# A change to a kernel

A Trainium2 kernel in raw Bass. Each change is traced through the code before it is run; then its result is given, and at the end why.

## The inputs

From the reference program:

~~~python
D_MODEL = 1024
BATCH = 1
SEQ = 512
DEPTH = 2
CHUNK = 64
Q_BLOCK = 128
EPS = 1e-6
MLA_HEADS = 6
MLA_Q_RANK = 256
MLA_KV_RANK = 128
MLA_NOPE = 64
MLA_ROPE = 32
MLA_V = 64
ROPE_THETA = 10000.0
DIFF_HEADS = 6
DIFF_QK = 32
DIFF_V = 2 * DIFF_QK
CH_HEADS = 4
CH_HD = 64
CH_LEFT = 8
CH_BAND = (CH_LEFT + 1) * CHUNK
REL_MAX = 256
N_REL = REL_MAX + CHUNK
MLA_WIDTH = MLA_HEADS * MLA_V
DIFF_WIDTH = DIFF_HEADS * DIFF_V
CH_WIDTH = CH_HEADS * CH_HD
MIX_WIDTH = MLA_WIDTH + DIFF_WIDTH + CH_WIDTH
IN_MLA = MLA_Q_RANK + MLA_KV_RANK + MLA_ROPE
IN_DIFF = 2 * DIFF_HEADS * 2 * DIFF_QK + DIFF_HEADS * DIFF_V
IN_CH = 3 * CH_WIDTH
IN_WIDTH = IN_MLA + IN_DIFF + IN_CH
D_FF = 2816
CONV_W = 3
HEAD_DIM = 64
ROT_DIM = HEAD_DIM // 4
ROPE_THETA_2 = 500000.0
A_Q_HEADS = 8
A_KV_HEADS = 2
A_WINDOW = 128
B_GROUPS = ((128, 1), (512, 4), (2048, 16))
N_B_GROUPS = 3
B_HEADS_PER_GROUP = 4
D_FF_2 = 4 * D_MODEL
PLE_DIM = 256
N_BRANCHES = 2
LN_EPS = 1e-5
B_W = B_HEADS * HEAD_DIM
def setup_inputs(seed=0):
    out = dict(first_inputs(seed))
    for name, value in second_inputs(seed + 1).items():
        if name != "x":
            out[name + "_2"] = value
    return out
def setup_inputs(seed=0):
    import zlib
    import numpy as np
    out = dict(_drawn_inputs(seed))
    spreads = {}
    factors = {'attn_norm': 3.848,
     'mla_q_norm': 8.0,
     'mla_kv_norm': 5.795,
     'diff_norm': 24.944,
     'mla_out_norm': 23.451,
     'chunk_out_norm': 26.044,
     'ffn_norm': 7.211,
     'ffn_conv_b': 6.729,
     'final_norm': 82.061,
     'b_gate_2': 114.825,
     'a_sink_2': 200.0,
     'b_ple_gate_2': 5.865}
    for name, (base, spread) in spreads.items():
        noise = np.random.default_rng([zlib.crc32(name.encode()), seed]).standard_normal(out[name].shape)
        drawn = base * np.exp(spread * noise) if base else spread * noise
        out[name] = __import__('jax').numpy.asarray(drawn.astype(out[name].dtype))
    for name, factor in factors.items():
        out[name] = (out[name] * factor).astype(out[name].dtype)
    return out
~~~

## The kernel

This version passes the check below. Parts that the changes do not touch are left out, as marked.

~~~python
import math
from contextlib import ExitStack
import numpy as np
import concourse.bass as bass
from concourse import mybir
F32 = mybir.dt.float32
F32R = mybir.dt.float32r
I32 = mybir.dt.int32
U8 = mybir.dt.uint8
ALU = mybir.AluOpType
ACT = mybir.ActivationFunctionType
AX = mybir.AxisListType
P = 128
S = 512
NTB = S // P
D = 1024
NC_ = D // P
L = 2
EPS, LN_EPS = 1e-6, 1e-5
NEG = -1e30
UNIT = 1024
RING = 4
MLA_H, MLA_NOPE, MLA_ROPE, MLA_V = 6, 64, 32, 64
MLA_QK = MLA_NOPE + MLA_ROPE
DIFF_H, DIFF_QK, DIFF_V = 6, 32, 64
CH_H, CH_HD, CHUNK, REL_MAX = 4, 64, 64, 256
FF1, FF1_C = 2816, 22
FF1_GROUPS = (8, 8, 6)
A_QH, A_KVH, HD = 8, 2, 64
B_G, B_HG = 3, 4
B_RES = (1, 4, 4)
B_DIL = (1, 4, 16)
FF2_GROUPS = 4
PLE = 256
ALPHA = (2 * L) ** 0.25
UNITS_1 = 4 + 6 + 4 + 6 + 2 + 1 + 8 + 2 * FF1_C + 8 * len(FF1_GROUPS)
UNITS_2 = 17 + 8 + 24 + 8 + 16 * FF2_GROUPS + 10
N_UNITS = L * (UNITS_1 + UNITS_2)
_COLS = [("attn_norm", 8, L), ("ffn_norm", 8, L), ("q_norm", 2, L), ("kv_norm", 1, L), ("mla_out", 3, L),
         ("diff_norm", 3, L), ("ch_out", 2, L), ("conv", 4 * 44, L), ("final", 8, 1), ("lam", 128, L),
         ("b_gate", 16, L), ("b_ple", 8, L), ("ln1_g", 8, L), ("ln1_b", 8, L), ("ln2_g", 8, L), ("ln2_b", 8, L),
         ("sink", 8, L)]
COL = {}
_at = 0
for _n, _w, _l in _COLS:
    for _i in range(_l):
        COL[_n, _i] = _at
        _at += _w
N_ALL = _at
N_COLS = COL["b_gate", 0]
K1 = dict(mask=0, ident=512, halves=640, ones=642, inv=643, sign=644, qs=645)
N_K1 = 648
K2 = dict(wa=0, w0=384, w1=768, w2=896, cos=1024, sin=1536, own=2048, avg=2560, eps=2561, avg0=2563)
N_K2 = 2564
ORDER_1 = ["cq0", "ck0", "cc0", "cc1", "cc2", "dq1", "stats", "dk1", "kr", "sp0", "sp1", "dq2", "dk2", "cq1", "ck1",
           "Q0", "K0", "Q1", "V0", "V1", "Q2", "Q3", "K1", "Q4", "Q5", "K2", "V2", "V3"]
FULL = ["cq0", "ck0", "cc0", "cc1", "cc2", "dq1", "dk1", "kr", "dq2", "dk2", "cq1", "ck1"]
ITEM_AT = {24: "Q0", 25: "K0", 26: "Q1", 27: "V0", 28: "V1", 29: "Q2", 30: "Q3", 31: "K1", 32: "Q4", 33: "Q5", 34: "K2",
           35: "V2", 36: "V3"}
TILES_1 = 4 + len(ORDER_1) + 8 + 2 * FF1_C + 8 * len(FF1_GROUPS)
def tile_1(l, name):
    return l * TILES_1 + 4 + ORDER_1.index(name)
def diff_slope(h):
    return float(np.float32(2.0) ** np.float32(-8.0 * (h + 1) / DIFF_H))
BANK = []
for _n, _ring in ([(4, (0, 1, 2, 3)), (len(ORDER_1), (2, 3)), (8 + 2 * FF1_C + 8 * len(FF1_GROUPS), (2, 3, 0, 1))] * L
                  + [(5, (0, 1, 2, 3)), (12 + 2 * NC_, (2, 3)), (2 * NC_ + 8 + 16 * FF2_GROUPS + 16, (0, 1, 2, 3))] * L):
    BANK += [_ring[_i % len(_ring)] for _i in range(_n)]
USE = [BANK[:_i].count(BANK[_i]) for _i in range(len(BANK))]
class Seq:
    def __init__(self):
        self.unit = self.tile = self.part = self.vgrp = self.chunk = self.val = self.sq = self.norm = 0
        self.s = self.task = self.o = self.x = self.rope = self.kcopy = self.bca = self.bcd = self.mu = 0
        self.sink = self.on = self.chunks = self.root = self.mean = self.back = self.sd = self.var = self.sums = self.aux = self.quarter = self.pair = self.ln = self.sig = 0
    def freed(self, bank):
        return BANK[:self.tile].count(bank)
def pieces(n_tiles, its):
    at = [k * its // (4 * n_tiles) for k in range(4 * n_tiles)]
    return [at.count(it) for it in range(its)], at[3::4]
class Task:
    def __init__(self, maps, n, kind, scale, vs, base, oc, qb, first, last, **more):
        self.maps, self.n, self.kind, self.scale, self.vs = maps, n, kind, scale, vs
        self.base, self.oc, self.qb, self.first, self.last = base, oc, qb, first, last
        self.more = more
def build(nc, xt, weights, cols, k1, k2, relb, pos_row, pos_col, pt, out):
    ctx = ExitStack()
    with ctx:
        sem = lambda n: ctx.enter_context(nc.semaphore(n))
        start = (nc.sbuf_base + 63) // 64 * 64
        size = 229344 - start
        ctx.enter_context(nc.sbuf_tensor("arena", [P, size], U8))
        top = [start]
        def take(nbytes):
            at = top[0]
            top[0] += (nbytes + 31) // 32 * 32
            assert top[0] <= start + size, (top[0], start + size)
            return at
        def place(name, shape, dtype, at):
            return nc.alloc_sbuf_tensor_at(name, shape, dtype, offset=at)
        KB2 = 2048
        x = place("x", [P, NC_, S], F32, take(8 * KB2))
        buf_at = [take(16 * KB2), take(16 * KB2)]
        hi = [place(f"hi{b}", [P, NC_, S], F32R, buf_at[b]) for b in range(2)]
        lo = [place(f"lo{b}", [P, NC_, S], F32R, buf_at[b] + 8 * KB2) for b in range(2)]
        raw = [place(f"w_raw{i}", [P, UNIT], F32, take(4096)) for i in range(RING)]
        whi = [place(f"w_hi{i}", [P, UNIT], F32R, take(4096)) for i in range(RING)]
        wlo = [place(f"w_lo{i}", [P, UNIT], F32R, take(4096)) for i in range(RING)]
        sq = [place(f"sq{i}", [P, S], F32, take(KB2)) for i in range(4)]
        rx = place("rx", [P, S], F32, take(KB2))
        tmp = [place(f"tmp{i}", [P, S], F32, take(KB2)) for i in range(3)]
        col_at = take(4 * N_COLS)
# ... lines 112 to 123 left out
        gate_s += [place(f"gate{i}", [P, S], F32, g2_at + i * KB2) for i in range(3)]
        assert g2_at + 3 * KB2 <= tab_at + 8192 + 5120 + 2 * KB2 and N_COLS >= S and K1["ident"] >= S
        own_at = top[0]
        own = start + size - own_at
        def carve(at, limit):
            pos = [at]
            def f(name, shape, dtype=F32):
                n = (4 * int(np.prod(shape[1:])) + 31) // 32 * 32
                t = place(name, shape, dtype, pos[0])
                pos[0] += n
                assert pos[0] <= limit, (name, pos[0], limit)
                return t
            return f
        O1 = carve(own_at, own_at + own)
        dq = [O1(f"dq{i}", [P, S]) for i in range(3)]
        dk = [O1(f"dk{i}", [P, S]) for i in range(3)]
        vd = O1("vd", [P, NTB, 384])
        vc = O1("vc", [P, NTB, 256])
        cm_at = own_at + 6 * KB2 + 4 * 4 * 640
# ... lines 143 to 160 left out
        EARLY = 25
# ... lines 162 to 185 left out
        ps = ctx.enter_context(nc.psum_tensor("ps", [P, 8, 512], F32))
        S_BANK, TO_BANK, C_BANK = (4, 5, 6), (7, 0, 1), (2, 3, 2, 3, 2, 4, 5, 6)
        MD_BANK, W_BANK, OT_BANK = 4, 5, (6, 7, 0, 1, 4, 6)
# ... lines 189 to 206 left out
        spare = small[0:1, 300:301]
        ident = kc1[:, K1["ident"]:K1["ident"] + P]
        ones = kc1[:, K1["ones"]:K1["ones"] + 1]
        halves = kc1[:, K1["halves"]:K1["halves"] + 2]
        one_avg = kc2[:, K2["avg"]:K2["avg"] + 1]
        avg = one_avg.to_broadcast([P, P])
        avg_first = kc2[:, K2["avg0"]:K2["avg0"] + 1].to_broadcast([P, P])
        eps_of = lambda k: kc2[0:1, K2["eps"] + k:K2["eps"] + k + 1]
        root_row = tmp[2][0:1, :]
        def pcol(name, layer, j):
            c = COL[name, layer] + j
            if c < N_COLS:
                return col[:, c:c + 1]
            c += N_K2 - N_COLS
            return kc2[:, c:c + 1]
# ... lines 222 to 224 left out
        w_used = sem("w_used")
        part_done = sem("part_done")
        d_free = [sem(f"d_free{i}") for i in range(4)]
        v_free = sem("v_free")
# ... lines 229 to 251 left out
        rs_ready = sem("rs_ready")
# ... lines 253 to 261 left out
        act_step = sem("act_step")
        tab_ready = sem("tab_ready")
        tab_act = sem("tab_act")
        rope_done = sem("rope_done")
# ... lines 266 to 287 left out
        def natural_out(l):
            own_square = sq[(NC_ + (2 * NC_ + 3) * l + 3) % 4][:, :].rearrange("p (q c) -> p q c", q=NTB)
            own_query = dq[0][:, :].rearrange("p (q c) -> p q c", q=NTB)
            return ([own_square, vd[:, :, 0:P], vd[:, :, P:2 * P]], [vd[:, :, 2 * P:3 * P], vm[:, :, 0:P], vm[:, :, P:2 * P]],
                    [own_query, vc[:, :, 0:P]])
        def tasks_1(b, l):
            d, c_, m_ = [], [], []
            dn, mn, cn = natural_out(l)
            for h in range(DIFF_H):
                for qb in range(NTB):
# ... lines 298 to 303 left out
                    after = [tile_1(l, f"dq{h // 2}"), tile_1(l, f"dk{h // 2}")] if h in (2, 4) and qb == 0 else []
                    d.append(Task(maps, n, "diff", diff_slope(h), [vd[:, kb, h * 64:h * 64 + 64] for kb in range(qb + 1)],
                                  0, None, qb, False, False, add=dist[:, off:off + n], after=after,
                                  out=dn[h // 2][:, qb, 64 * (h % 2):64 * (h % 2) + 64], ss=4 * h + qb))
# ... lines 308 to 331 left out
        def tasks_2(l):
            ts = []
            for h in range(A_QH):
                for qb in range(NTB):
# ... lines 336 to 339 left out
                    ts.append(Task([(stack[4 + h % 2][:, qb * P:(qb + 1) * P],
                                     stack[2 * kv][:, k0 * P:k1_ * P], stack[2 * kv + 1][:, k0 * P:k1_ * P])], n, "sink", HD ** -0.5, [v2[:, kb, kv * 64:kv * 64 + 64] for kb in range(k0, k1_)],
                                   0, None, qb, False, False, out=ao[h // 2][:, qb, 64 * (h % 2):64 * (h % 2) + 64], at=len(ts) + 1, stacked=48 * l + 5 + h,
                                   add=kc2[:, K2["wa"] + off:K2["wa"] + off + n], sink=pcol("sink", l, h)))
            for g in range(B_G):
                for h in range(B_HG):
                    for qb in range(NTB):
                        k0, k1_ = (max(qb - 1, 0), min(qb + 2, NTB)) if g == 0 else (qb, qb + 1)
                        n = P * (k1_ - k0)
                        off = P if g == 0 and qb == 0 else 0
                        at = K2[f"w{g}"] + off
                        c = 2 * g + h // 2
                        vo = 128 + 256 * g + 64 * h
# ... lines 353 to 359 left out
        def head_2(l, n):
            if n < A_QH:
                return [(aq[n // 2], stack[4 + n % 2], None)], slice(64 * (n % 2), 64 * (n % 2) + 64), L + 17 * l + 5, 48 * l + 5 + n
            m = n - A_QH
            c, p = m // 2, m % 2
            return ([(bq[c], stack[4 + p], None), (bk[c], stack[2 * p], stack[2 * p + 1])], slice(64 * p, 64 * p + 64),
                    L + 17 * l + 5 + 2 * (c + 1), 48 * l + 15 + 3 * m)
        def other(r):
            return slice(64 - r.start, 128 - r.start)
        TASKS = {("1", l): tasks_1(1 - l % 2, l) for l in range(L)}
# ... lines 370 to 378 left out
        def slots_1(l):
            a, b = in_buf[l], 1 - in_buf[l]
            return lambda i: (mk[b][2:6] + mq[b][2:4], mq[b][4:6]) if i < EARLY else (pr[a], pT[a])
        def slots_2(i):
            return pr2, pT2
        QUARTERS = {it: 2 for it in range(24)}
        AHEAD_1 = 1
        QUARTERS.update({0: 2 - AHEAD_1, 14: 4, 15: 0, 16: 0, 17: 4})
        FULL_END = [1, 3, 5, 7, 9, 11, 13, 14, 17, 19, 21, 23]
        CC_END = [FULL_END[FULL.index(f"cc{i}")] for i in range(3)]
        AT_STATS, AT_SPREAD, AT_KR = 12, 15, 20
        AT_FACTOR, AT_SCALE, N_TURN = 44, 46, 5
        SCALE_AT = [AT_SCALE + 2 * k for k in range(N_TURN)]
        AT_PAIR = 64
        N_ROPE, N_GATE, N_CHAIN, N_COMBINE = 12, 10, 3, 3
        FILL_KIND = [("R", "R", "G")[k % 3] for k in range(18)] + ["G"] * 4
        FILL, FILL_END = pieces(N_ROPE + N_GATE, len(TASKS["2", 0]))
# ... lines 396 to 408 left out
            def first_unit(s):
                sp.dma_start(raw[s][:, :], weights[s]).then_inc(w_loaded[s], 16)
            def first_x(c):
                sp.dma_start(x[:, c, :], xt[c * P:(c + 1) * P, :]).then_inc(x_in[c], 16)
# ... lines 413 to 428 left out
        def _(pool):
            def load_high(s, i, first=False):
                if not first:
                    pool.wait_ge(w_used, i * RING + (s + 1 - RING))
                pool.dma_start(whi[s][:, :], weights[i * RING + s]).then_inc(w_hi_in[s], 16)
            def low_half(s, i):
                pool.wait_ge(w_loaded[s], i * 16 + 16)
                pool.wait_ge(w_hi_in[s], i * 16 + 16)
                nc.gpsimd.tensor_tensor(wlo[s][:, :], raw[s][:, :], whi[s][:, :].bitcast(F32),
                                        ALU.subtract).then_inc(w_split, 1)
            for s in range(2):
                load_high(s, 0, True)
            for s in range(2):
                low_half(s, 0)
            for s in range(2, RING):
                load_high(s, 0, True)
            low_half(2, 0)
            with pool.Fori(1, N_UNITS // RING) as i:
# ... lines 447 to 453 left out
        def _(pe):
            q = Seq()
            def product(out_ap, w, xx, first, last, need):
                if need is not None:
                    pe.wait_ge(lo_ready, need)
                nc.tensor.matmul(out_ap, w[0], xx[0], start=first, stop=False)
                nc.tensor.matmul(out_ap, w[1], xx[0], start=False, stop=False)
                return nc.tensor.matmul(out_ap, w[0], xx[1], start=False, stop=last)
            def tile(slot, bank, off, step, m, src, kcs, need, wait_unit=None, wait_free=None):
                if wait_unit is not None:
                    pe.wait_ge(w_split, wait_unit)
                if wait_free is not None:
                    pe.wait_ge(d_free[bank], wait_free)
                for n, kc in enumerate(kcs):
                    w = slice(off + n * step, off + n * step + m)
                    last = product(ps[0:m, bank, :], (whi[slot][:, w], wlo[slot][:, w]),
                                   (src[0][:, kc, :], src[1][:, kc, :]), n == 0, n == len(kcs) - 1,
                                   None if need is None else need + n + 1)
                return last
            def dense(n, src, nk, need=None, lead=0):
                if need is not None and n > 1:
                    def here(j):
                        pe.wait_ge(w_split, q.unit + j + 1)
                        if USE[q.tile + j]:
                            pe.wait_ge(d_free[BANK[q.tile + j]], USE[q.tile + j])
                    def chunk_of(j, kc):
                        pe.wait_ge(lo_ready, need + kc + 1)
                        w, slot = slice(kc * P, (kc + 1) * P), (q.unit + j) % 4
                        last = product(ps[:, BANK[q.tile + j], :], (whi[slot][:, w], wlo[slot][:, w]),
                                       (src[0][:, kc, :], src[1][:, kc, :]), kc == 0, kc == nk - 1, None)
                        if kc == nk - 1:
                            last.then_inc(w_used, 1)
# ... lines 486 to 500 left out
                def four(i, js):
                    for j in js:
                        free = USE[t0 + j]
                        tile((u0 + j) % 4, BANK[t0 + j], 0, P, P, src, kcs, need, i * 4 + (u0 + j + 1),
                             (i + free) if t0 >= 4 else (free if free else None)).then_inc(w_used, 1)
# ... lines 506 to 514 left out
            def spread(bank, src_cols, rows=P):
                for tb in range(NTB):
                    a = src_cols(tb)
                    last = nc.tensor.matmul(ps[:, bank, tb * P:(tb + 1) * P], a, ident, start=True, stop=True)
                return last
            def wide(w):
                return lambda tb: rst[:, tb, w:w + 1].to_broadcast([P, P])
            def sums():
                for tb in range(NTB):
                    last = nc.tensor.matmul(ps[:, 4 + tb, 0:1], rx[:, tb * P:(tb + 1) * P], ones, start=True, stop=True)
                last.then_inc(sum_done, 1)
            def first_sums():
                bank = BANK[q.tile]
                pe.wait_ge(sq_used, q.sq)
                if USE[q.tile]:
                    pe.wait_ge(d_free[bank], USE[q.tile])
                for tb in range(NTB):
                    last = nc.tensor.matmul(ps[:, bank, tb:tb + 1], rx[:, tb * P:(tb + 1) * P], ones, start=True, stop=True)
                last.then_inc(sum_done, 1)
                q.tile += 1
            def first_spread():
                pe.wait_ge(rs_ready, q.norm + 1)
                if USE[q.tile]:
                    pe.wait_ge(d_free[BANK[q.tile]], USE[q.tile])
                spread(BANK[q.tile], wide(0)).then_inc(bc_ready, 1)
                q.tile += 1
                q.norm += 1
            def input_norm():
                if q.bca:
                    pe.wait_ge(r_ready, q.bca)
                q.sq += NC_
                pe.wait_ge(sq_used, q.sq)
                sums()
            def input_spread(copied=1):
                pe.wait_ge(rs_ready, q.norm + 1)
                spread(4, wide(0)).then_inc(bc_ready, 1)
                q.norm += 1
                q.bca += copied
            def all_read():
                for b in range(4):
                    pe.wait_ge(d_free[b], q.freed(b))
                pe.wait_ge(v_free, 4 * q.vgrp)
# ... lines 557 to 580 left out
            def natural(t, kc, tb):
                return t[:, kc, tb * P:(tb + 1) * P]
            def by4(t, kc, tb):
                return t[:, kc, tb:S:4]
            def quarters(n, src):
                for _ in range(n):
                    tile_part(q.unit % 4, BANK[q.tile], src, q.quarter % 4)
                    q.quarter += 1
            def tile_part(slot, bank, src, k):
                if k == 0:
                    pe.wait_ge(w_split, q.unit + 1)
                    pe.wait_ge(d_free[bank], USE[q.tile])
                for kc in (2 * k, 2 * k + 1):
                    w = slice(kc * P, (kc + 1) * P)
                    last = product(ps[:, bank, :], (whi[slot][:, w], wlo[slot][:, w]), (src[0][:, kc, :], src[1][:, kc, :]),
                                   kc == 0, kc == NC_ - 1, None)
                if k == 3:
                    last.then_inc(w_used, 1)
                    q.unit += 1
                    q.tile += 1
            def attention_1(ts, slots, fill):
                n = len(ts)
                on0 = q.on
                for it in range(-1, n + 3):
                    if it + 1 < n:
# ... lines 606 to 610 left out
                        for tile_n in t.more.get("after", ()):
                            pe.wait_ge(d_free[BANK[tile_n]], USE[tile_n] + 1)
                        for lq, rk in t.maps:
                            if q.s >= 3:
                                pe.wait_ge(s_free, q.s - 2)
                            nc.tensor.matmul(ps[:, S_BANK[q.s % 3], 0:t.n], lq, rk, start=True, stop=True).then_inc(s_done, 1)
                            q.s += 1
                    if it >= 0:
# ... lines 619 to 642 left out
            def turn_chunk(src, c, need):
                if c in (0, 1):
                    pe.wait_ge(d_free[C_BANK[c]], q.freed(C_BANK[c]))
                elif c < N_TURN:
                    pe.wait_ge(lo_ready, need + c - 1)
                else:
                    pe.wait_ge(on_ready, q.on)
                q.chunks += 1
                pe.wait_ge(on_scaled, q.chunks)
                for tb in range(NTB):
                    last = nc.tensor.transpose(ps[:, C_BANK[c], tb * P:(tb + 1) * P], src[:, tb, :], ident)
                last.then_inc(chunk_turned, 1)
            def attention(l, ts, slots, fill):
                n = len(ts)
                for it in range(-1, n + 3):
                    if it + 1 < n:
# ... lines 659 to 664 left out
                        s_ap = ps[:, S_BANK[q.s % 3], 0:t.n]
                        nc.tensor.matmul(s_ap, lq, kh, start=True, stop=False)
                        nc.tensor.matmul(s_ap, lq, kl, start=False, stop=True).then_inc(s_done, 1)
                        q.s += 1
                    if it >= 0:
# ... lines 670 to 704 left out
            def keep_busy(n, rows):
                for _ in range(n):
                    nc.tensor.matmul(ps[:, 2, :], ident, rows, start=True, stop=True)
            pe.wait_ge(par_in, 48)
            keep_busy(1, kc1[:, 0:S])
            for l in range(L):
                a, b = in_buf[l], 1 - in_buf[l]
                A, B = (hi[a], lo[a]), (hi[b], lo[b])
# ... lines 713 to 721 left out
                M = (mhi, mlo)
                def item(name):
                    kind, j = name[0], int(name[1])
                    unit = {"Q": j // 3, "K": 2, "V": 2}[kind]
                    slot, bank, free = (q.unit + unit) % 4, BANK[q.tile], USE[q.tile]
                    done = (w_used, 3) if name == "V3" else (part_done, 1)
                    if kind == "Q":
                        tile(slot, bank, j % 3 * P, 3 * P, P, M, [0, 1], mneed,
# ... lines 730 to 732 left out
                    else:
# ... lines 734 to 736 left out
                        product(ps[:, bank, 0:384], (mhi[:, 2, j * P:(j + 1) * P], mlo[:, 2, j * P:(j + 1) * P]),
                                (whi[slot][:, 384:768], wlo[slot][:, 384:768]), True, True, None).then_inc(*done)
                    q.tile += 1
                    if name == "V3":
                        q.unit += 3
                oneed = q.chunk
# ... lines 743 to 745 left out
                def fill(it):
# ... lines 747 to 758 left out
                    elif it == AT_SPREAD:
# ... lines 760 to 765 left out
                        q.tile += 2
                    elif it in ITEM_AT:
                        item(ITEM_AT[it])
                    elif it - 2 in SCALE_AT:
# ... lines 770 to 799 left out
            def embed(pneed, js):
                for j in js:
                    tile(q.unit % 4, BANK[q.tile], j * P, 4 * P, P, (phi, plo), (0, 1), pneed, q.unit + 1,
                         USE[q.tile]).then_inc(w_used if j == 3 else part_done, 1)
                    q.tile += 1
                q.unit += 1 if 3 in js else 0
# ... lines 806 to 826 left out
            pe.wait_ge(sq_ready, q.sq)
            nc.tensor.matmul(ps[0:1, 4, :], one_avg, sq[(q.sq - 1) % 4][:, :], start=False, stop=True).then_inc(sq_used, 1)
            factor_from_row()
            A, B = (hi[0], lo[0]), (hi[1], lo[1])
            M = (ohi, olo)
            def first_mean(t):
                pe.wait_ge(d_free[BANK[t]], USE[t] + 1)
                nc.tensor.matmul(shift_by, avg_first, x[:, 0, :], start=True, stop=True).then_inc(shift_ready, 1)
            def layer_norm(pneed=None):
                q.mu += NC_ - 2
# ... lines 837 to 842 left out
                pe.wait_ge(x_shifted, q.x)
                nc.tensor.matmul(mean_of, avg, x[:, NC_ - 1, :], start=False, stop=True).then_inc(mean_ready, 1)
                pe.wait_ge(sq_ready, q.sq)
                nc.tensor.matmul(ps[0:1, 4, :], one_avg, sq[(q.sq - 1) % 4][:, :], start=False, stop=True).then_inc(sq_used, 1)
                factor_from_row(pneed)
            for l in range(L):
# ... lines 849 to 927 left out
        def _(dve):
            q = Seq()
            V = nc.vector
            step = [0]
            def link(ins):
                step[0] += 1
                ins.then_inc(dve_step, 1)
                dve.wait_ge(dve_step, step[0])
            def tile_ready(last=True):
                if last:
                    dve.wait_ge(w_used, q.unit + 1)
                    q.unit += 1
                else:
                    dve.wait_ge(part_done, q.part + 1)
                    q.part += 1
            def free():
                b = d_free[BANK[q.tile]]
                q.tile += 1
                return b
            def low(src, dst, i):
                dve.wait_ge(hi_ready, q.chunk + 1)
                V.tensor_tensor(dst[1][:, i, :], src, dst[0][:, i, :].bitcast(F32), ALU.subtract).then_inc(lo_ready, 1)
                q.chunk += 1
            def produce(n, val, dst, at=0, where=None):
                where = where or (lambda i, k: tmp[k % 2][:, :])
                v0 = q.val
                for i in range(n + 1):
                    if i < n:
                        if i >= 2:
                            dve.wait_ge(lo_ready, q.chunk)
                        val(i, where(i, v0 + i)).then_inc(val_ready, 1)
                        q.val += 1
                    if i:
                        low(where(i - 1, v0 + i - 1), dst, at + i - 1)
            def add_square(c, n=NC_):
                q.sq += 1
                dve.wait_ge(sq_ready, q.sq)
                to, so_far = (rx[:, :] if n < NC_ - 1 or c == n - 1 else acc), (rx[:, :] if n < NC_ - 1 else acc)
                if c == 1:
                    V.tensor_tensor(to, sq[(q.sq - 2) % 4][:, :], sq[(q.sq - 1) % 4][:, :], ALU.add).then_inc(sq_used, 2)
                elif c > 1:
                    dve.wait_ge(sq_used, q.sq - 1)
                    V.tensor_tensor(to, so_far, sq[(q.sq - 1) % 4][:, :], ALU.add).then_inc(sq_used, 1)
            def add_x(c):
                if 0 < c < NC_ - 1:
                    if c > 1:
                        dve.wait_ge(x_summed, q.mu)
                    V.tensor_tensor(rx[:, :] if c == NC_ - 2 else acc, x[:, 0, :] if c == 1 else acc, x[:, c, :],
                                    ALU.add).then_inc(x_summed, 1)
                    q.mu += 1
            def prep_low(c, gain, dst):
                dve.wait_ge(hi_ready, q.chunk + 1)
                V.scalar_tensor_tensor(out=dst[1][:, c, :], in0=x[:, c, :], scalar=gain(c), in1=dst[0][:, c, :].bitcast(F32),
                                       op0=ALU.mult, op1=ALU.subtract).then_inc(lo_ready, 1)
                q.chunk += 1
# ... lines 983 to 1001 left out
            def scaled(out_ap, bank, rows=slice(0, P)):
                return V.tensor_tensor(out_ap, ps[rows, bank, :], rx[rows, :], ALU.mult)
# ... lines 1004 to 1084 left out
            R = slice(64, 96)
            swap16 = list(range(16, 32)) + list(range(16))
            swap8 = list(range(8, 16)) + list(range(8)) + list(range(16, 32))
            def distances():
                dve.wait_ge(pos_in, 32)
                posf = tmp[0]
                pci = small[:, 292:296]
                link(V.tensor_copy(posf[:, :], cos1[:, :].bitcast(I32)))
                link(V.tensor_copy(pci, small[:, 296:300].bitcast(I32)))
                for qb in range(NTB):
                    off, n = P * (qb * (qb + 1) // 2), P * (qb + 1)
                    V.tensor_scalar(dist[:, off:off + n], posf[:, 0:n], pci[:, qb:qb + 1], None, ALU.subtract).then_inc(tab_ready, 1)
            def distances_masked():
                for qb in range(NTB):
                    off, n = P * (qb * (qb + 1) // 2), P * (qb + 1)
                    dve.wait_ge(tab_act, qb + 1)
                    link(V.tensor_tensor(dist[:, off:off + n], kc1[:, S - n:S], dist[:, off:off + n], ALU.subtract))
            def angles():
# ... lines 1103 to 1106 left out
                MAGIC = 1.5 * 2 ** 23
                inv = kc1[R, K1["inv"]:K1["inv"] + 1]
                link(V.tensor_scalar(ang[R, :], posf[R, :], inv, None, ALU.mult))
                link(V.tensor_scalar(tk[R, :], ang[R, :], 1.0 / (2 * math.pi), MAGIC, ALU.mult, ALU.add))
# ... lines 1111 to 1113 left out
                PI = 3.1415925
# ... lines 1115 to 1117 left out
                link(V.tensor_tensor(ang[R, :], ang[R, :], tk[R, :], ALU.add))
                V.tensor_scalar(cos1[R, :], ang[R, :], PI, -PI, ALU.min, ALU.max).then_inc(tab_ready, 1)
            def signed_sine():
                dve.wait_ge(tab_act, NTB + 2)
                V.memset(cos1[0:64, :], 1.0)
                link(V.tensor_scalar(sin1[R, :], sin1[R, :], kc1[R, K1["sign"]:K1["sign"] + 1], None, ALU.mult))
                link(V.tensor_copy(cos1[96:128, :], sin1[R, :]))
            def rope_96_turn(t):
                if q.rope:
                    dve.wait_ge(rope_done, q.rope)
                q.rope += 1
                link(V.stream_shuffle(tmp[2][R, :], t[R, :], swap16))
                V.tensor_tensor(tmp[2][R, :], tmp[2][R, :], sin1[R, :], ALU.mult).then_inc(rope_turned, 1)
            def rope_96_add(t):
                dve.wait_ge(rope_turned, q.rope)
                link(V.tensor_tensor(t[R, :], t[R, :], cos1[R, :], ALU.mult))
                V.tensor_tensor(t[96:128, :], t[R, :], tmp[2][R, :], ALU.add)
                V.tensor_tensor(t[R, :], t[R, :], tmp[2][R, :], ALU.add).then_inc(rope_done, 1)
            def residual(after=None):
                for c in range(NC_):
                    tile_ready()
                    V.tensor_tensor(x[:, c, :], x[:, c, :], ps[:, BANK[q.tile], :], ALU.add).then_inc(free(), 1)
                    if after:
                        after(c)
            kr = tmp[1]
            for l in range(L):
                a, b = in_buf[l], 1 - in_buf[l]
                A, B = (hi[a], lo[a]), (hi[b], lo[b])
# ... lines 1146 to 1159 left out
                dve.wait_ge(rs_ready, q.norm)
                V.tensor_copy(rstx, rst[:, :, 0]).then_inc(tab_ready, 1)
                li = 0.8 - 0.6 * math.exp(-0.3 * l)
                lp = COL["lam", l]
                lv = col[:, lp:lp + 128].rearrange("p (a d) -> p a d", a=4)
                link(V.tensor_tensor(tmp[2][:, 0:64].rearrange("p (a d) -> p a d", a=2), lv[:, 0:4:2, :], lv[:, 1:4:2, :], ALU.mult))
                V.reduce_sum(lamt[:, 0:2], tmp[2][:, 0:64].rearrange("p (a d) -> p a d", a=2), axis=AX.X).then_inc(tab_ready, 1)
                if l == 0:
                    dve.wait_ge(tab_ready, NTB + 2)
                    angles()
                def query(i, bank):
                    return V.scalar_tensor_tensor(out=dq[i][:, :], in0=ps[:, bank, :], scalar=kc1[:, K1["qs"] + i:K1["qs"] + i + 1],
                                                  in1=rx[:, :], op0=ALU.mult, op1=ALU.mult)
                dve.wait_ge(d_free[BANK[q.tile]], USE[q.tile] + 1)
# ... lines 1174 to 1197 left out
                def side(it):
# ... lines 1199 to 1229 left out
                    elif it == AT_KR:
                        dve.wait_ge(*landed("kr"))
                        rope_96_turn(kr)
                    elif ITEM_AT.get(it - 1, " ")[0] == "Q":
                        name = ITEM_AT[it - 1]
                        dve.wait_ge(part_done, q.part + list(ITEM_AT).index(it - 1) + 1)
                        V.tensor_tensor(mq[b][int(name[1])][:, :], ps[:, bank_of(name), :], cos1[:, :],
                                        ALU.mult).then_inc(freed(name), 1)
# ... lines 1238 to 1258 left out
                def low_turned(c):
                    dve.wait_ge(hi_ready, q.chunk + 1)
                    V.scalar_tensor_tensor(out=A[1][:, c, :], in0=ps[:, C_BANK[c], :], scalar=gains[c],
                                           in1=A[0][:, c, :].bitcast(F32), op0=ALU.mult, op1=ALU.subtract).then_inc(lo_ready, 1)
                    q.chunk += 1
                def scale_heads(t, f):
                    t4 = t.rearrange("p q (h d) -> p q h d", h=2)
                    V.tensor_tensor(t4, t4, f.to_broadcast([P, NTB, 2, 64]), ALU.mult).then_inc(on_scaled, 1)
                def scale_rows(t, f):
                    V.tensor_tensor(t, t, f.to_broadcast([P, NTB, P]), ALU.mult).then_inc(on_scaled, 1)
# ... lines 1269 to 1271 left out
                attention_1(TASKS["1", l], slots_1(l), lamt[:, 4:5], side)
                q.tile = l * TILES_1 + 4 + len(ORDER_1)
                q.unit += 3
                q.part += len(ITEM_AT) - 1
                dve.wait_ge(on_ready, q.on)
                link(V.tensor_tensor(ss[:, 24:48], ss[:, 24:48], rinvs[:, 24:48], ALU.mult))
# ... lines 1278 to 1294 left out
                ff = 0
                for g in FF1_GROUPS:
                    for c in range(g):
                        fc = ff + c
# ... lines 1299 to 1302 left out
                        for k in range(2):
# ... lines 1304 to 1308 left out
                            V.scalar_tensor_tensor(out=cv[k], in0=hb[k][:, 0:S], scalar=cw(0, j), in1=cv[k],
                                                   op0=ALU.mult, op1=ALU.add).then_inc(tab_ready, 1)
                        q.aux += 1
                        dve.wait_ge(act_step, q.aux)
# ... lines 1313 to 1317 left out
                    ff += g
                    if ff < FF1_C:
                        residual()
                    elif l + 1 < L:
# ... lines 1322 to 1324 left out
            def factor_from_row():
                q.sums += 1
                dve.wait_ge(sum_done, q.sums)
                V.reciprocal(rst[:, :, 0], ps[:, 5, 0:4]).then_inc(rs_ready, 1)
                q.norm += 1
                dve.wait_ge(bc_ready, q.norm)
# ... lines 1331 to 1335 left out
            A, B = (hi[0], lo[0]), (hi[1], lo[1])
            cos2, sin2 = kc2[:, K2["cos"]:K2["cos"] + S], kc2[:, K2["sin"]:K2["sin"] + S]
            def shifted(c):
                if c == 0:
# ... lines 1340 to 1359 left out
                def center(c):
                    if c == NC_ - 1:
                        dve.wait_ge(sq_ready, q.sq)
                    V.tensor_tensor(x[:, c, :], x[:, c, :], mean_of, ALU.subtract).then_inc(x_centered, 1)
# ... lines 1364 to 1411 left out
                def stack_low(src, high, low, r, n_high):
                    dve.wait_ge(stack_hi, n_high)
                    to = (low, low) if low is not None else (high,)
                    for dst, rows in zip(to, (other(r), r)):
                        V.tensor_tensor(dst[rows, :], src[r, :], high[r, :].bitcast(F32), ALU.subtract).then_inc(stack_lo, 1)
# ... lines 1417 to 1524 left out
        def _(act):
            q = Seq()
            A_ = nc.scalar.activation
# ... lines 1528 to 1532 left out
            def high(src, dst, i, **kw):
                A_(dst[0][:, i, :], src, ACT.Identity if kw else ACT.Copy, **kw).then_inc(hi_ready, 1)
            def split_high(n, dst, at=0, where=None):
                where = where or (lambda i, k: tmp[k % 2][:, :])
                for i in range(n):
                    q.val += 1
                    act.wait_ge(val_ready, q.val)
                    high(where(i, q.val - 1), dst, at + i)
            def square(src):
                if q.sq >= 4:
                    act.wait_ge(sq_used, q.sq - 3)
                A_(sq[q.sq % 4][:, :], src, ACT.Square).then_inc(sq_ready, 1)
                q.sq += 1
            def x_written(c):
                t = q.tile - NC_ + c
                act.wait_ge(d_free[BANK[t]], USE[t] + 1)
            def prep(gain, dst, ready=True):
                for c in range(NC_):
                    if ready:
                        x_written(c)
                    else:
                        act.wait_ge(x_in[c], 16)
                    A_(dst[0][:, c, :], x[:, c, :], ACT.Copy, scale=gain(c)).then_inc(hi_ready, 1)
                for c in range(NC_):
                    square(x[:, c, :])
            def root(n_cols):
                q.var += 1
                act.wait_ge(var_ready, q.var)
                A_(sdv[:, :, 0:n_cols], var[:, :, 0:n_cols], ACT.Sqrt).then_inc(sd_ready, 1)
            def root_table():
                A_(spare, ident[0:1, 0:1], ACT.Sqrt)
            def row_root(k, row):
                A_(root_row, row, ACT.Sqrt, bias=eps_of(k)).then_inc(row_rooted, 1)
            def tile_ready(last=True):
                if last:
                    act.wait_ge(w_used, q.unit + 1)
                    q.unit += 1
                else:
                    act.wait_ge(part_done, q.part + 1)
                    q.part += 1
            def free():
                b = d_free[BANK[q.tile]]
                q.tile += 1
                return b
            def take_values(dst, n_units, n, at, scale=None):
                q.unit += n_units
                act.wait_ge(w_used, q.unit)
                for tb in range(NTB):
                    kw = {"scale": rstx[:, tb:tb + 1]} if scale else {}
                    A_(dst[:, tb, at:at + n], ps[:, 4 + tb, 0:n], ACT.Copy, **kw).then_inc(v_free, 1)
# ... lines 1583 to 1602 left out
                for it in range(n + 3):
                    if it < n:
                        t, s = ts[it], ts[it].s0
                        act.wait_ge(s_free, s + 1)
                        if t.kind == "sink":
                            q.sink += 1
                            act.wait_ge(ngm_ready, q.sink)
                            A_(esk(s), t.more["sink"], ACT.Exp, bias=ngm(s))
                        p_ap = slots(it)[0][it % 4][:, 0:t.n]
                        A_(p_ap, p_ap, ACT.Exp, bias=t.more.get("m", ngm(s)), scale=-1.0,
                           accum_out=t.more.get("d", rsum(s))).then_inc(exp_done, 1)
                        q.s += 1
                    stacks(it)
                    if 0 <= it - 2 < n:
                        i, t = it - 2, ts[it - 2]
                        act.wait_ge(t_done, t.id + 1)
                        if t.id >= 2:
                            act.wait_ge(pv_done, t.id - 1)
                        A_(slots(i)[1][t.id % 2][:, 0:t.n], ps[:, TO_BANK[i % 3], 0:t.n], ACT.Copy).then_inc(pt_ready, 1)
                    side(it)
            act.wait_ge(par_in, 48)
            prep(lambda c: pcol("attn_norm", 0, c), (hi[0], lo[0]), ready=False)
            act.dma_start(bias[:, 0:2, :], relb[0][:, 0:2, :]).then_inc(aux_in, 16)
            act.dma_start(bias[:, 2:4, :], relb[0][:, 2:4, :]).then_inc(aux_in, 16)
            R = slice(64, 96)
            tabs = 0
            kr = tmp[1]
            for l in range(L):
                a, b = in_buf[l], 1 - in_buf[l]
                A, B = (hi[a], lo[a]), (hi[b], lo[b])
                if l:
                    prep(lambda c: pcol("attn_norm", 1, c), A)
                if l == 0:
                    for qb in range(NTB):
                        off, n = P * (qb * (qb + 1) // 2), P * (qb + 1)
                        tabs += 1
                        act.wait_ge(tab_ready, tabs)
                        A_(dist[:, off:off + n], dist[:, off:off + n], ACT.Abs).then_inc(tab_act, 1)
                q.tile += 2
                act.wait_ge(d_free[BANK[q.tile]], USE[q.tile] + 1)
                A_(sdv[:, :, 0:1], var[:, :, 0:1], ACT.Sqrt).then_inc(sd_ready, 1)
                q.tile += 1
                q.norm += 1
                act.wait_ge(bc_ready, q.norm)
                A_(rx[:, :], ps[:, BANK[q.tile], :], ACT.Copy).then_inc(free(), 1)
                tabs += 2 + (l == 0)
                act.wait_ge(tab_ready, tabs)
                if l == 0:
                    A_(sin1[R, :], sin1[R, :], ACT.Sin).then_inc(tab_act, 1)
                    A_(cos1[R, :], cos1[R, :], ACT.Sin).then_inc(tab_act, 1)
                A_(lamt[:, 2:4], lamt[:, 0:2], ACT.Exp).then_inc(tab_act, 1)
                q.unit += 2
                take_values(vd, 4, 384, 0, True)
                take_values(vc, 2, 256, 0, True)
                mval = [tmp[0], tmp[2], cc[2]]
                bank_of = lambda name: BANK[tile_1(l, name)]
                freed = lambda name: d_free[BANK[tile_1(l, name)]]
                landed = lambda name: (d_free[BANK[tile_1(l, name)]], USE[tile_1(l, name)] + 1)
                gains = ([pcol("diff_norm", l, i) for i in range(3)] + [pcol("ch_out", l, i) for i in range(2)]
                         + [pcol("mla_out", l, i) for i in range(3)])
                def high_turned(c):
                    q.chunks += 1
                    act.wait_ge(chunk_turned, q.chunks)
                    A_(A[0][:, c, :], ps[:, C_BANK[c], :], ACT.Copy, scale=gains[c]).then_inc(hi_ready, 1)
                def side(it):
                    if it - 2 in CC_END:
                        i = CC_END.index(it - 2)
                        act.wait_ge(*landed(f"cc{i}"))
                        square(cc[i][:, :])
                    elif it == AT_STATS + 1:
                        act.wait_ge(*landed("stats"))
                        root(2)
                    elif it == AT_SPREAD + 2:
                        q.bcd += 1
                        act.wait_ge(bc_used, q.bcd)
                        high(mval[0][:, :], (mhi, mlo), 0)
                        for i in (1, 2):
                            act.wait_ge(*landed(f"sp{i - 1}"))
                            high(mval[i][:, :], (mhi, mlo), i)
                        q.norm += 1
                    elif it - 1 in ITEM_AT:
                        name = ITEM_AT[it - 1]
                        kind, j, bank = name[0], int(name[1]), bank_of(name)
                        if name == "V3":
                            act.wait_ge(w_used, q.unit + len(FULL) + 3)
                        else:
                            q.part += 1
                        if kind in "KV" and name != "V3":
                            act.wait_ge(part_done, q.part)
                        if kind == "K":
                            A_(mk[b][2 * j][0:64, :], ps[0:64, bank, :], ACT.Copy)
                            A_(mk[b][2 * j + 1][0:64, :], ps[64:128, bank, :], ACT.Copy).then_inc(freed(name), 1)
                        elif kind == "V":
                            A_(vm[:, j, :], ps[:, bank, 0:384], ACT.Copy).then_inc(freed(name), 1)
                    elif it == AT_FACTOR:
                        q.var += 1
                        act.wait_ge(var_ready, q.var)
                        A_(fac[:, 0:28], fac[:, 0:28], ACT.Sqrt).then_inc(sd_ready, 1)
# ... lines 1701 to 1710 left out
                q.unit += len(FULL) + 3
                q.tile = l * TILES_1 + 4 + len(ORDER_1)
                if l + 1 < L:
                    act.dma_start(bias[:, :, :], relb[l + 1]).then_inc(aux_in, 16)
# ... lines 1715 to 1730 left out
                ff = 0
                for g in FF1_GROUPS:
                    for c in range(g):
                        fc = ff + c
                        for k in range(2):
# ... lines 1736 to 1739 left out
                            A_(cv[k], hb[k][:, 2:S + 2], ACT.Identity, bias=pcol("conv", l, 3 * 44 + j),
                               scale=pcol("conv", l, 2 * 44 + j)).then_inc(act_step, 1)
                        tabs += 2
                        act.wait_ge(tab_ready, tabs)
                        A_(gt[:, :], cv[1], ACT.Silu).then_inc(act_step, 1)
                        split_high(1, A, c, where=lambda i, k: fv[k % 2])
# ... lines 1746 to 1758 left out
            A, B = (hi[0], lo[0]), (hi[1], lo[1])
            def square_shifted(c):
                q.x += 1
                act.wait_ge(x_shifted, q.x)
                square(x[:, c, :])
            def embedded(j):
                tile_ready(last=(j % 4 == 3))
                A_(pes[j][:, :], ps[:, BANK[q.tile], :], ACT.Copy).then_inc(free(), 1)
# ... lines 1767 to 1785 left out
            for l in range(L):
# ... lines 1787 to 1789 left out
                def stack_high(src, high, low, r):
                    for rows in (r, other(r)) if low is not None else (r,):
                        A_(high[rows, :], src[r, :], ACT.Copy).then_inc(stack_hi, 1)
                for kv in range(A_KVH):
                    stack_high(ak, stack[2 * kv], stack[2 * kv + 1], slice(64 * kv, 64 * kv + 64))
                for n in range(2):
                    (part,), r, _, _ = head_2(l, n)
                    stack_high(*part, r)
                take_values(v2, 4, 384, 0)
                take_values(v2, 4, 512, 384)
                def gate(j):
                    tile_ready()
                    A_(gate_s[j][:, :], ps[:, BANK[q.tile], :], ACT.Identity,
                       bias=pcol("b_gate", l, 8 * (j % 2) + j // 2)).then_inc(free(), 1)
                def gates(it):
                    for k, kind in enumerate(FILL_KIND):
                        if FILL_END[k] + 1 == it and kind == "G":
                            gate(FILL_KIND[:k].count("G"))
                        elif FILL_END[k] + 1 == it:
                            q.tile += 1
                            q.unit += 1
                def stacks(it):
                    n = (it + 5) // 4
                    if it % 4 == 3 and n < A_QH + 12:
                        parts, r, ropes, _ = head_2(l, n)
                        act.wait_ge(rope_done, ropes)
                        for src, high, low in parts:
                            A_(high[r, :], src[r, :], ACT.Copy).then_inc(stack_hi, 1)
                    elif it % 4 == 0 and A_QH <= it // 4 + 1 < A_QH + 12:
                        parts, r, _, _ = head_2(l, it // 4 + 1)
                        src, high, _ = parts[1]
                        A_(high[other(r), :], src[r, :], ACT.Copy).then_inc(stack_hi, 1)
                attention(TASKS["2", l], slots_2, stacks, gates)
                def turned_high(c):
                    act.wait_ge(o_turned, 6 * l + c + 1)
                    high(ps[:, OT_BANK[c], :], (ohi, olo), c)
# ... lines 1826 to 1879 left out
def weight_stream(a):
    units = []
    def unit(*parts):
        u = np.zeros((P, UNIT), np.float32)
        at = 0
        for w in parts:
            k = w.shape[0] // P
            v = w.reshape(k, P, w.shape[1]).transpose(1, 0, 2).reshape(P, -1)
            u[:, at:at + v.shape[1]] = v
            at += v.shape[1]
        units.append(u)
    def full(w):
        for c in range(w.shape[1] // P):
            unit(w[:, c * P:(c + 1) * P])
    def wide(w, k):
        for r in range(0, w.shape[0], k * P):
            unit(w[r:r + k * P])
    for l in range(L):
        w = a["w_in"][l]
        def cols_of(at, j):
            unit(w[:, at + j * P:at + (j + 1) * P])
# ... lines 1901 to 1924 left out
        f = 0
        for g in FF1_GROUPS:
            for c in range(f, f + g):
                unit(up[:, c * P:(c + 1) * P])
# ... lines 1929 to 1958 left out
    def put(name, l, v):
        n = v.size // P
        cols[:, COL[name, l]:COL[name, l] + n] = v.reshape(n, P).T
# ... lines 1962 to 1972 left out
def constants():
    p, c = np.arange(P)[:, None], np.arange(S)[None]
    k1 = np.zeros((P, N_K1), np.float32)
    k1[:, 0:S] = np.where((c >= 384 + CHUNK) & (p < CHUNK), NEG, 0.0)
    k1[:, K1["ident"]:K1["ident"] + P] = np.eye(P)
    k1[:64, K1["halves"]] = 1
    k1[64:, K1["halves"] + 1] = 1
    k1[:, K1["ones"]] = 1
    half = MLA_ROPE // 2
    inv = np.float32(10000.0) ** (-np.arange(half, dtype=np.float32) / np.float32(half))
    k1[64:96, K1["inv"]] = np.tile(inv, 2)
    k1[64:80, K1["sign"]] = -1
    k1[80:96, K1["sign"]] = 1
    for h in range(DIFF_H):
        k1[64 * (h % 2):64 * (h % 2) + 64, K1["qs"] + h // 2] = DIFF_QK ** -0.5 / diff_slope(h)
    k2 = np.zeros((P, N_K2), np.float32)
    c3 = np.arange(384)[None] - P
    k2[:, K2["wa"]:K2["wa"] + 384] = np.where(abs(p - c3) > 128, NEG, 0.0)
    k2[:, K2["w0"]:K2["w0"] + 384] = np.where(abs(p - c3) > 64, NEG, 0.0)
    c1 = np.arange(P)[None]
    k2[:, K2["w1"]:K2["w1"] + P] = np.where(abs(p - c1) > 64, NEG, 0.0)
    k2[:, K2["w2"]:K2["w2"] + P] = np.where((p - c1) % (B_DIL[2] // B_RES[2]) != 0, NEG, 0.0)
    inv = np.float32(500000.0) ** (-np.arange(0, 16, 2, dtype=np.float32) / np.float32(16))
    ang = (np.arange(S, dtype=np.float32)[:, None] * inv[None]).astype(np.float32)
    cos, sin = np.cos(ang.astype(np.float64)).T, np.sin(ang.astype(np.float64)).T
    k2[:, K2["cos"]:K2["cos"] + S] = 1
    for b in (0, 64):
        k2[b:b + 16, K2["cos"]:K2["cos"] + S] = np.concatenate([cos, cos])
        k2[b:b + 16, K2["sin"]:K2["sin"] + S] = np.concatenate([sin, -sin])
    k2[:, K2["avg"]] = 1.0 / D
    k2[:, K2["avg0"]] = 1.0 / P
    k2[:, K2["eps"]] = EPS
    k2[:, K2["eps"] + 1] = LN_EPS
    for r in range(B_RES[1]):
        k2[:, K2["own"] + r * P:K2["own"] + (r + 1) * P] = (c1 // 4 == p % 32) & (c1 % 4 == r)
    return k1, k2
def kernel(**inputs):
# ... lines 2010 to 2027 left out
    args = [nc.dram_tensor(n, v.shape, mybir.dt.from_np(v.dtype), kind="ExternalInput").ap() for n, v in arrays.items()]
    args.append(nc.dram_tensor("out", (D, S), F32, kind="ExternalOutput").ap())
# ... lines 2030 to 2033 left out
~~~

## The check

Each version is built for the chip and then run in the instruction-level simulator with its race detector on. The run must end, and the outputs must be finite and agree with the reference within bounds. A version can fail by a data race, a semaphore race, a deadlock, NaN or inf, wrong values, a read of memory that it has not written, or a refusal by the build. The simulator fills memory that was never written with NaN and refuses most reads of bytes that still belong to an earlier tile.

## Change 1, to the kernel above

~~~diff
--- before.py
+++ after.py
@@ -55,15 +55,15 @@
 ORDER_1 = ["cq0", "ck0", "cc0", "cc1", "cc2", "dq1", "stats", "dk1", "kr", "sp0", "sp1", "dq2", "dk2", "cq1", "ck1",
            "Q0", "K0", "Q1", "V0", "V1", "Q2", "Q3", "K1", "Q4", "Q5", "K2", "V2", "V3"]
 FULL = ["cq0", "ck0", "cc0", "cc1", "cc2", "dq1", "dk1", "kr", "dq2", "dk2", "cq1", "ck1"]
-ITEM_AT = {24: "Q0", 25: "K0", 26: "Q1", 27: "V0", 28: "V1", 29: "Q2", 30: "Q3", 31: "K1", 32: "Q4", 33: "Q5", 34: "K2",
-           35: "V2", 36: "V3"}
+ITEM_AT = {24: "Q0", 25: "K0", 26: "Q1", 27: "V0", 28: "V1", 29: "Q2", 30: "Q3", 31: "K1", 33: "Q4", 34: "Q5", 36: "K2",
+           38: "V2", 39: "V3"}
 TILES_1 = 4 + len(ORDER_1) + 8 + 2 * FF1_C + 8 * len(FF1_GROUPS)
 def tile_1(l, name):
     return l * TILES_1 + 4 + ORDER_1.index(name)
 def diff_slope(h):
     return float(np.float32(2.0) ** np.float32(-8.0 * (h + 1) / DIFF_H))
 BANK = []
-for _n, _ring in ([(4, (0, 1, 2, 3)), (len(ORDER_1), (2, 3)), (8 + 2 * FF1_C + 8 * len(FF1_GROUPS), (2, 3, 0, 1))] * L
+for _n, _ring in ([(4, (2, 3, 0, 1)), (len(ORDER_1), (2, 3)), (8 + 2 * FF1_C + 8 * len(FF1_GROUPS), (2, 3, 0, 1))] * L
                   + [(5, (0, 1, 2, 3)), (12 + 2 * NC_, (2, 3)), (2 * NC_ + 8 + 16 * FF2_GROUPS + 16, (0, 1, 2, 3))] * L):
     BANK += [_ring[_i % len(_ring)] for _i in range(_n)]
 USE = [BANK[:_i].count(BANK[_i]) for _i in range(len(BANK))]
@@ -1645,14 +1645,15 @@
                 q.norm += 1
                 act.wait_ge(bc_ready, q.norm)
                 A_(rx[:, :], ps[:, BANK[q.tile], :], ACT.Copy).then_inc(free(), 1)
+                act.wait_ge(tab_ready, tabs + 1)
+                q.unit += 2
+                take_values(vd, 4, 384, 0, True)
                 tabs += 2 + (l == 0)
                 act.wait_ge(tab_ready, tabs)
                 if l == 0:
                     A_(sin1[R, :], sin1[R, :], ACT.Sin).then_inc(tab_act, 1)
                     A_(cos1[R, :], cos1[R, :], ACT.Sin).then_inc(tab_act, 1)
                 A_(lamt[:, 2:4], lamt[:, 0:2], ACT.Exp).then_inc(tab_act, 1)
-                q.unit += 2
-                take_values(vd, 4, 384, 0, True)
                 take_values(vc, 2, 256, 0, True)
                 mval = [tmp[0], tmp[2], cc[2]]
                 bank_of = lambda name: BANK[tile_1(l, name)]
~~~

### Trace

1. Hunks in order.
 - `ITEM_AT`: Q4 32→33, Q5 33→34, K2 34→36, V2 35→38, V3 36→39. This touches the layer-1-type `fill`/`side` branches, banks 2 and 3, `part_done`, `w_used` and `d_free`.
 - `BANK`: the first four tiles of each first-type layer go from (0,1,2,3) to (2,3,0,1). `USE` is recomputed.
 - ScalarE: `q.unit += 2` and `take_values(vd, ...)` move ahead of the Sin/Exp group, behind a new `tab_ready >= tabs + 1`. This touches `vd`, `rstx`, banks 4–7, `w_used` and `v_free`.

2. Tile identity. ScalarE does `q.tile += 2`, waits on the third tile for `var`, then reads the fourth into `rx`. Tiles 0,1 are therefore the dq0/dk0 products, 2 the sums and 3 the spread. New banks are dq0 2, dk0 3, sums 0, spread 1. Each bank still occurs once among the four, so `USE` is unchanged for every later tile: cq0 (tile 4, bank 2) keeps 1 in layer 0. Layer 1 enters after a last segment of 8+44+24=76 tiles, 19 full rings.

3. Can cq0 overwrite dq0 in bank 2? `tile_part` at k == 0 has `pe.wait_ge(d_free[bank], USE[q.tile])`. With USE 1 in layer 0, that is now dq0's release. ck0 in bank 3 likewise waits for dk0's release. The overwrite is closed by that line.

4. Does that wait create a cycle? cq0's unit follows 2+4+2 units, and `q.unit` selects its ring slot, so the values come first on TensorE. VectorE reaches `query` after `rstx`, the lambda sum, `angles` and the wait for the spread's release. ScalarE releases the spread before the moved block. If the left-out VectorE lines wait for Sin or Exp before releasing dq0, ScalarE first needs unit count 6, which TensorE reaches without cq0, and `tab_ready` counts that VectorE posts before `query`. No cycle appears in what is printed.

5. Banks 0 and 1 are later transpose targets (`TO_BANK = (7, 0, 1)`). Could the sums or spread still be in use? VectorE reads the sums before the `rs_ready` that `first_spread` waits for. The spread is read by ScalarE's `rx` copy, ahead of every attention Exp in its strict FIFO; transposes consume those Exps. Both old readers precede the reuse.

6. `keep_busy` writes `ps[:, 2, :]`, now dq0's bank. The printed call stands before the layer loop; dq0's first product has `first` true and follows on TensorE, where the Trainium skill says matmuls complete in program order. Lines 713–721 are left out, so another call between dq0 and its reader cannot be excluded, nor assumed.

7. How scores learn that dk0's copy is done lies in left-out lines. The printed `all_read` waits on all four banks through `q.freed`, which follows the new map. A hard-coded bank is not visible in that wait.

8. `tab_ready` count, layer 0: four distance increments give tabs=4. `V.tensor_copy(rstx...)` is fifth, `reduce_sum` sixth, the angle clamp seventh. The new wait is 5, so `rstx` is written. Then `tabs += 3` gives 7. In layer 1 `tabs += 2` covers `rstx` and the sum, so tabs+1 is again `rstx`. VectorE alone posts these, in order.

9. Moved values: `q.unit` goes 0→2→6, and `take_values` waits `w_used >= 6`; `vc` then waits 8. `v_free` still receives four for `vd`, then four for `vc`. `tab_act` order stays Sin, Sin, Exp, so `signed_sine`'s `NTB + 2` is unchanged. Could an `angles` scratch lie inside `vd`? The definitions are left out; `vd` is its own `O1` region, and the printed wait after `reduce_sum` protects `tmp[2]` instead.

10. `ITEM_AT`: the key order is the same, so `list(ITEM_AT).index` and the `part_done` counts hold (Q4 is still ninth). Side work falls at 34, 35, 37, 39 and 40, below `AT_FACTOR` 44; the turns begin at 48. No printed branch value collides.

11. Are the late items ready? There are 24 differential tasks; the factor at 44 covers those plus the chunk tasks, which fits the latent heads starting near 40 (the task order is left out). Q4, Q5 and K2 serve the last heads. V3's ScalarE copy at side(40) precedes the pT copy for any task from 39 on (issued at it 41 or later), so `pt_ready` covers it on a FIFO engine. Probability slots in `mk`/`mq` end at task 25, and delay only widens that gap. The three weight units are held until 39 while one ring slot stays free; later units serve the following dense work.

12. Weighing. No printed line fails. The riskiest new access is cq0 writing bank 2 after dq0, closed by `pe.wait_ge(d_free[bank], USE[q.tile])`. What remains is a hard-coded bank in left-out lines, chiefly another `keep_busy`. The forecast is a pass.

Verdict before the run: it passes the check (chance of passing: 77 in 100).

### Result

The version passed the check.

## Why change 1 passed

A near version failed with a data race:

~~~text
RaceCondition: Single-core race (core 0)
READ(small_75) without proper synchronization with prior op WRITE(small_75) which is DVE instruction #24, but this READ is only synchronized with DVE instructions through #23.
Prior Instruction I-15561 : DVE TensorCopy wait:S[rs_ready]>=1 out=[dt.float32@small_75_set+288:[[320, 128], [1, 4]]] in=[dt.float32@small_75_set+144:[[320, 128], [8, 4]]]  update:S[tab_ready]++1
Current Instruction I-21811 : ACT Activation wait:S[w_used]>=6 out=[dt.float32@vd_93_set:[[1536, 128], [1, 384]]] in=[dt.float32@ps_set+2048:[[4096, 128], [1, 384]], 0, dt.float32@small_75_set+288:[[320, 128], [1, 1]], 0] func=ActivationFunctionType.Copy  update:S[v_free]++1
~~~

From that version to this one:

~~~diff
--- before.py
+++ after.py
@@ -1646,7 +1646,8 @@
                 act.wait_ge(bc_ready, q.norm)
                 A_(rx[:, :], ps[:, BANK[q.tile], :], ACT.Copy).then_inc(free(), 1)
-                tabs += 2 + (l == 0)
+                act.wait_ge(tab_ready, tabs + 1)
                 q.unit += 2
                 take_values(vd, 4, 384, 0, True)
+                tabs += 2 + (l == 0)
                 act.wait_ge(tab_ready, tabs)
                 if l == 0:
~~~

The fragile place is the moved `take_values(vd, 4, 384, 0, True)`. Its Copy is scaled by `rstx[:, tb:tb + 1]`, which VectorE writes with `V.tensor_copy(rstx, rst[:, :, 0]).then_inc(tab_ready, 1)`. Before the change, `act.wait_ge(tab_ready, tabs)` stood ahead of that read. The move takes the read in front of that wait, so `act.wait_ge(tab_ready, tabs + 1)` must replace it.

In layer 0 four distance increments bring `tab_ready` to 4, the `rstx` copy makes it 5, and `tabs + 1` is 5.

The near version issued the same four copies with no `tab_ready` wait past the distance increments ahead of them. Its message names the pair: DVE TensorCopy I-15561 writes `small_75_set+288` and posts `tab_ready`; ACT Activation I-21811 reads that address after waiting only for `w_used` at 6. `w_used` counts TensorE's weight units and does not order the copy. ScalarE was ordered through DVE #23; the copy is #24.

The deciding rule is the message's: a read must be ordered after another engine's write by a wait the reader has passed. The skill's big-picture page agrees that engines synchronize only through semaphores.

The bank rotation keeps `USE` unchanged outside the first four tiles of each first-type layer, and `tile_part` waits `d_free[bank]` before reusing bank 2 or 3.

On a chip. No chip run of this version is shown, and a pass in the simulator leaves that open.

The trace in hindsight. Step 8 decided it: it numbers the `rstx` copy fifth on `tab_ready` and matches the new wait of 5. Step 9's count of 6 for `w_used` agrees with the near message.

One step is false. Step 2 says `USE` is unchanged for every later tile, but the first four tiles of layer 1 change with their banks: dq0 and dk0 go from 20 to 34, and the sums and the spread from 34 to 20. The waits read the same table, so nothing breaks. Step 11 is loose: "Probability slots in `mk`/`mq` end at task 25"; `i < EARLY` with `EARLY = 25` makes the last such index 24. The margin only grows.

Step 12 ranked cq0's write to bank 2 as riskiest, yet the near run failed at `rstx`, which step 8 had closed.

Steps 4, 6, 7 and 11 rested partly on left-out lines. The pass settles for the simulator the doubts about another `keep_busy`, a hard-coded bank and a cycle through dq0's release.

To carry over. When a ScalarE block is moved ahead of a semaphore wait, list every operand it reads, per-partition scale pointers included, and check that a wait still in front of it counts past the write of each one.
